# A change to a kernel

A Trainium2 kernel in Tile for eight cores. Each change is traced through the code before it is run; then its result is given, and at the end why.

## The inputs

From the reference program:

~~~python
D_MODEL = 1024
BATCH = 1
SEQ = 1024
DEPTH = 2
MIX_WIDTH = D_MODEL
A_WIDTH = MIX_WIDTH // 2
B_WIDTH = MIX_WIDTH - A_WIDTH
A_HEADS = 8
A_HEAD_DIM = A_WIDTH // A_HEADS
B_HEADS = 8
CHUNK = 128
CONV_WIDTH = 3
IN_COLS = 2 * A_WIDTH + 3 * B_WIDTH
POOL_WINDOWS = (2, 4, 8, 16)
POOL_GROUPS = len(POOL_WINDOWS)
POOL_GROUP_DIM = D_MODEL // POOL_GROUPS
N_GROUPS = 4
EXPERTS_PER_GROUP = 8
N_EXPERTS = N_GROUPS * EXPERTS_PER_GROUP
TOP_K = 2
D_EXPERT = D_MODEL // 2
DISPATCH_BLOCK = 128
EPS = 1e-6
N_EVEN = (DEPTH + 1) // 2
N_ODD = DEPTH // 2
kernel_name = "hybrid_sgu_conv_pool_hmoe_adaln"
_drawn_inputs = setup_float32
def setup_float32(seed: int = 0) -> dict:
    key = jax.random.key(0)
    ks = jax.random.split(key, 24)
    D = D_MODEL
    def nrm(k, shape, scale):
        return jax.random.normal(k, shape, jnp.float32) * scale
    gate_offset = jnp.concatenate([jnp.zeros((2 * D,), jnp.float32), jnp.ones((D,), jnp.float32),
                                   jnp.zeros((2 * D,), jnp.float32), jnp.ones((D,), jnp.float32)])
    return {
        "x": nrm(ks[0], (BATCH, SEQ, D), 1.0),
        "c": nrm(ks[1], (BATCH, D), 1.0),
        "w_ada": nrm(ks[2], (DEPTH, D, 6 * D), 0.25 * D ** -0.5),
        "b_ada": nrm(ks[3], (DEPTH, 6 * D), 0.02) + gate_offset,
        "norm_mix_g": 1.0 + nrm(ks[4], (DEPTH, D), 0.02),
        "norm_ffn_g": 1.0 + nrm(ks[5], (DEPTH, D), 0.02),
        "w_in_even": nrm(ks[6], (N_EVEN, D, IN_COLS), D ** -0.5),
        "sgu_norm_g": 1.0 + nrm(ks[7], (N_EVEN, A_WIDTH), 0.02),
        "w_spatial": nrm(ks[8], (N_EVEN, A_HEADS, CHUNK, CHUNK), CHUNK ** -0.5),
        "b_spatial": 1.0 + nrm(ks[9], (N_EVEN, A_HEADS, CHUNK), 0.02),
        "conv_w": nrm(ks[10], (N_EVEN, CONV_WIDTH, B_WIDTH), CONV_WIDTH ** -0.5),
        "w_out_even": nrm(ks[11], (N_EVEN, MIX_WIDTH, D), MIX_WIDTH ** -0.5),
        "w_pool": nrm(ks[12], (N_ODD, POOL_GROUPS, POOL_GROUP_DIM, POOL_GROUP_DIM), POOL_GROUP_DIM ** -0.5),
        "pool_scale": 1.0 + nrm(ks[13], (N_ODD, D), 0.02),
        "w_group_router": nrm(ks[14], (DEPTH, D, N_GROUPS), D ** -0.5),
        "b_group_router": nrm(ks[15], (DEPTH, N_GROUPS), 0.01),
        "w_expert_router": nrm(ks[16], (DEPTH, D, N_EXPERTS), D ** -0.5),
        "b_expert_router": nrm(ks[17], (DEPTH, N_EXPERTS), 0.01),
        "moe_w_gate": nrm(ks[18], (DEPTH, N_EXPERTS, D, D_EXPERT), D ** -0.5),
        "moe_w_up": nrm(ks[19], (DEPTH, N_EXPERTS, D, D_EXPERT), D ** -0.5),
        "moe_w_down": nrm(ks[20], (DEPTH, N_EXPERTS, D_EXPERT, D), D_EXPERT ** -0.5),
        "final_norm_g": 1.0 + nrm(ks[21], (D,), 0.02),
    }
def setup_float32(seed=0):
    import zlib
    import numpy as np
    out = dict(_drawn_inputs(seed))
    spreads = {}
    factors = {'sgu_norm_g': 8.575,
     'pool_scale': 10.155,
     'b_group_router': 26.301,
     'b_expert_router': 11.318,
     'final_norm_g': 7.581,
     'norm_ffn_g': 3.132,
     'b_spatial': 4.304}
    for name, (base, spread) in spreads.items():
        noise = np.random.default_rng([zlib.crc32(name.encode()), seed]).standard_normal(out[name].shape)
        drawn = base * np.exp(spread * noise) if base else spread * noise
        out[name] = __import__('jax').numpy.asarray(drawn.astype(out[name].dtype))
    for name, factor in factors.items():
        out[name] = (out[name] * factor).astype(out[name].dtype)
    return out
def setup_inputs():
    return {k: jnp.asarray(v).astype(jnp.bfloat16) for k, v in setup_float32(0).items()}
~~~

## The kernel

This version passes the check below. Parts that the changes do not touch are left out, as marked.

~~~python
import numpy as np
import concourse.bass as bass
from concourse import mybir
from concourse import masks
from contextlib import ExitStack, nullcontext
BF = mybir.dt.bfloat16
F16 = mybir.dt.float16
F32 = mybir.dt.float32
U32 = mybir.dt.uint32
I32 = mybir.dt.int32
ALU = mybir.AluOpType
ACTF = mybir.ActivationFunctionType
AX = mybir.AxisListType
# ... lines 14 to 18 left out
W0 = 24
# ... lines 20 to 42 left out
def kernel(tc, ins, outs):
    nc = tc.nc
    V, A, P, T, SP = nc.vector, nc.scalar, nc.gpsimd, nc.tensor, nc.sync
# ... lines 46 to 52 left out
    with ExitStack() as es:
        cp = es.enter_context(tc.sbuf_pool(name="const", bufs=1))
        wp = es.enter_context(tc.sbuf_pool(name="wts", bufs=11))
        sp = es.enter_context(tc.sbuf_pool(name="work", bufs=1))
        rp = es.enter_context(tc.sbuf_pool(name="rot", bufs=2))
        dp = es.enter_context(tc.tile_pool(name="dram", bufs=1, space=bass.MemoryType.DRAM))
        pp = es.enter_context(tc.psum_pool(name="psum", bufs=6))
        pa_pool = es.enter_context(tc.psum_pool(name="psacc", bufs=1))
        def ps(shape, dt=F32):
            return pp.tile(shape, dt, name="ps", tag="ps")
        def after(inst, *earlier):
            for e_ in earlier:
                tc.add_manual_dep(inst.ins, e_.ins.name,
                                  mybir.DependencyInfo(mybir.DependencyClass.Sync, mybir.DependencyReason.DATA), reason="load order")
# ... lines 67 to 86 left out
        ident32 = cp.tile([128, 128], F32, name="ident32")
# ... lines 88 to 95 left out
        P.affine_select(out=tri[:], in_=onesb[:], pattern=[[1, 128]], compare_op=ALU.is_gt, fill=0.0, base=0, channel_multiplier=-1)
        caus = cp.tile([128, 128], BF, name="caus")
        P.affine_select(out=caus[:], in_=onesb[:], pattern=[[1, 128]], compare_op=ALU.is_ge, fill=0.0, base=0, channel_multiplier=-1)
# ... lines 99 to 113 left out
        epsc = cp.tile([128, 1], F32, name="epsc")
# ... lines 115 to 118 left out
        junk = cp.tile([128, 1], F32, name="junk")
        c2 = cp.tile([32, 128], BF, name="c2")
        P.dma_start(out=c2[16:28, :], in_=ins["conv_w"][0].rearrange("w (k p) -> (w k) p", p=128))
        P.dma_start(out=c2[28:32, :], in_=ins["sgu_norm_g"][0].rearrange("(k p) -> k p", p=128))
        P.dma_start(out=c2[0:8, :], in_=ins["pool_scale"][0].rearrange("(k p) -> k p", p=128))
        P.dma_start(out=c2[8:16, :], in_=ins["final_norm_g"][:].rearrange("(k p) -> k p", p=128))
        wsp = sp.tile([128, 8, 128], BF, name="wsp", tag="yr3")
        P.dma_start(out=wsp[:], in_=ins["w_spatial"][0].rearrange("h t s -> t h s"))
        ctab = cp.tile([128, 65], F32, name="ctab")
        P.dma_start(out=ctab[:], in_=table[bass.ds(pid, 1), :].rearrange("a f -> (a f)").partition_broadcast(128))
# ... lines 129 to 139 left out
        def modulation(l, w, *dep):
            p_ = ps([128, 6, 2])
            for j in range(6):
                for k in range(8):
                    mm = T.matmul(p_[:, j, :], w[j // 3][:, k, (j % 3) * 128:(j % 3 + 1) * 128], chl[:, k, :], start=k == 0, stop=k == 7)
                    after(mm, *dep)
            mine = sp.tile([128, 6], F32, name="modmine%d" % l)
            red = V.tensor_reduce(mine[:], p_[:], AX.X, ALU.add)
            return red, mine
        def exchange_mod(every, mine):
            with tc.collective(replica_groups=GROUPS, shared_outs=[every[:]], sems=1) as cc:
                (recv,) = cc.sems
                inc = cc.remote_dma_broadcast_einops(every[:], mine[:], remote_sem=recv, repeat="R p f -> S p R f")
                cc.wait_inc(recv, inc, acquire=[every[:]])
        def finish_mod(l, every):
# ... lines 155 to 160 left out
            return dict(last=last, Am=Am, Bm=mod[:, 0:8], gm=mod[:, 16:24], Af=Af, Bf=mod[:, 24:32], gf=mod[:, 40:48])
        e0 = sp.tile([128, 8, 6], F32, name="modall0")
        red0, mm0 = modulation(0, wa0)
# ... lines 164 to 166 left out
        xT = sp.tile([128, 8, 130], F32, name="xT", tag="xT")
        p1 = ps([128, 8, 128], BF)
        p2 = ps([128, 8, 2], BF)
# ... lines 170 to 173 left out
        A.copy(xT[:, :, 2:130], p1[:])
        x_there = V.tensor_copy(xT[:, :, 0:2], p2[:])
# ... lines 176 to 181 left out
        wa1 = [wchunk(ins["w_ada"][1, :, i * 384:(i + 1) * 384].rearrange("(k p) f -> p k f", p=128)) for i in range(2)]
        def small(out_, in_):
            after(P.dma_start(out=out_, in_=in_), red0)
        wr = [cp.tile([128, 8, 36], BF, name="wr%d" % l) for l in range(2)]
        br = [cp.tile([1, 36], BF, name="br%d" % l) for l in range(2)]
        def load_router(l, dep):
            for out_, in_ in ((wr[l][:, :, 0:32], ins["w_expert_router"][l].rearrange("(k p) e -> p k e", p=128)),
                              (wr[l][:, :, 32:36], ins["w_group_router"][l].rearrange("(k p) e -> p k e", p=128)),
                              (br[l][:, 0:32], ins["b_expert_router"][l:l + 1, :]), (br[l][:, 32:36], ins["b_group_router"][l:l + 1, :])):
                after(P.dma_start(out=out_, in_=in_), dep)
# ... lines 192 to 197 left out
        p_ = ps([128, 128], BF)
# ... lines 199 to 202 left out
        m0 = finish_mod(0, e0)
        def rstd_of(x, n):
            sq = sp.tile([128, 8, n], BF, name="sq", tag="sq")
            A.activation(sq[:, 0:6], x[:, 0:6], ACTF.Square)
            P.tensor_tensor(sq[:, 6:8], x[:, 6:8], x[:, 6:8], ALU.mult)
            pm = ps([128, n])
            for b in range(8):
                T.matmul(pm[:], onesk[:], sq[:, b, :], start=b == 0, stop=b == 7)
            rstd = sp.tile([128, n], F32, name="rstd", tag="rstd")
            A.activation(rstd[:], pm[:], ACTF.Sqrt, bias=epsc[:])
            V.reciprocal(rstd[:], rstd[:])
            return rstd
        def rstd_tok(sq, nb):
            pm = ps([128, 1])
            for b in range(8):
                T.matmul(pm[:], sq[:, b, :], onesk[:, 0:1], start=b == 0, stop=b == 7)
            r = sp.tile([128, 1], F32, name="rtok", tag="rtok")
# ... lines 220 to 245 stand in the diff
        def row_of(dgs, out_):
            for hf in range(2):
                pt = ps([128, 512])
                for n in range(2):
                    T.matmul(pt[:], onesb[:], dgs[n][:, 4 * hf:4 * hf + 4].rearrange("p a b -> p (a b)"), start=n == 0, stop=n == 1)
                A.copy(out_[:, 512 * hf:512 * hf + 512], pt[:])
        def router_consts(l, m, *dep):
            w32 = sp.tile([128, 8, 36], F32, name="w32", tag="w32")
            after(A.copy(w32[:], wr[l][:]), *dep)
            pw = ps([1, 36])
            T.matmul(pw[:], onesb[0:1, 0:1], br[l][:], start=True, stop=False)
            for k in range(8):
                T.matmul(pw[:], m["Bf"][:, k:k + 1], w32[:, k, :], start=False, stop=k == 7)
            wrow = sp.tile([1, 36], F32, name="wrow", tag="wrow")
            A.copy(wrow[:], pw[:])
            return w32, wrow
        def router_row(wrow):
            pw2 = ps([128, 36])
            T.matmul(pw2[:], ones32[:].to_broadcast([1, 128]), wrow[:], start=True, stop=True)
            wb = sp.tile([128, 36], F32, name="wb", tag="wb")
            A.copy(wb[:], pw2[:])
            return wb
# ... lines 268 to 275 stand in the diff
        xr0 = sp.tile([128, 8, 130], F32, name="xr0", tag="big0")
        hs = [sp.tile([128, 8, 130], BF, name="h%d" % i, tag="h%s" % ("hi", "lo")[i]) for i in range(2)]
        for hf in range(2):
            bs = slice(4 * hf, 4 * hf + 4)
            V.tensor_tensor(xr0[:, bs], xT[:, bs], rstd0[:].unsqueeze(1).to_broadcast([128, 4, 130]), ALU.mult)
        for hf in range(4):
            bs = slice(2 * hf, 2 * hf + 2)
            for b in range(2 * hf, 2 * hf + 2):
                A.activation(hs[0][:, b, :], xr0[:, b, :], ACTF.Identity, bias=m0["Bm"][:, b:b + 1], scale=m0["Am"][:, b:b + 1])
                V.tensor_scalar(xr0[:, b, :], xr0[:, b, :], m0["Am"][:, b:b + 1], m0["Bm"][:, b:b + 1], ALU.mult, ALU.add)
            V.tensor_tensor(hs[1][:, bs], xr0[:, bs], hs[0][:, bs], ALU.subtract)
        pv = ps([128, 8, 64])
        for k in range(8):
# ... lines 289 to 304 stand in the diff
            for g in range(4 // per):
                p_ = ps([128, per, n])
                for mm in range(per):
                    m = g * per + mm
                    for k in range(8):
                        for s in range(2):
                            T.matmul(p_[:, mm, :], w_in[cidx][:, k, m * 128:(m + 1) * 128], hs[s][:, k, lo:130],
                                     start=k == 0 and s == 0, stop=k == 7 and s == 1)
                tiles.append(p_)
# ... lines 314 to 316 left out
        p_ = ps([128, 32], BF)
# ... lines 318 to 320 left out
        p1 = ps([128, 8, 128], BF)
        for h in range(8):
            T.transpose(p1[:, h, :], wsp[:, h, :], identb[:])
        V.tensor_tensor(wT[:], p1[:], caus[:].unsqueeze(1).to_broadcast([128, 8, 128]), ALU.mult)
        pc = dmajor(3, 130, 0)
        z = sp.tile([128, 4, 130], F32, name="z", tag="xe")
        for g in range(2):
            A.copy(z[:, 2 * g:2 * g + 2, :], pc[g][:])
        px = dmajor(4, 130, 0)
        for g in range(2):
            V.tensor_tensor(z[:, 2 * g:2 * g + 2, :], z[:, 2 * g:2 * g + 2, :], px[g][:], ALU.mult)
        V.tensor_scalar(z[:, :, 0:2], z[:, :, 0:2], flag, None, ALU.mult)
        cv = sp.tile([128, 4, 128], F32, name="cv", tag="cvt")
        for b in range(4):
            V.tensor_scalar(cv[:, b, :], z[:, b, 0:128], col2[:, 16 + b:17 + b], None, ALU.mult)
# ... lines 336 to 343 stand in the diff
            T.matmul(o, vh[:, hd, :], wT[:, hd, :], start=True, stop=False)
            T.matmul(o, vl[:, hd, :], wT[:, hd, :], start=False, stop=True)
# ... lines 346 to 352 stand in the diff
        P.tensor_tensor(yl[:, 0:4], y32[:, 0:4], yh[:, 0:4], ALU.subtract)
        (pb,) = dmajor(2, 128, 2)
        ylast = V.tensor_tensor(y32[:, 4:8, :], cv[:], pb[:], ALU.mult)
        A.copy(yh[:, 4:8], y32[:, 4:8])
        V.tensor_tensor(yl[:, 4:8], y32[:, 4:8], yh[:, 4:8], ALU.subtract)
        after(V.tensor_copy(sel[:].rearrange("p a b -> p (a b)"), sel32[:]), ylast)
# ... lines 359 to 365 stand in the diff
            for kh in range(2):
                for hf in range(2):
                    if kh == 1 and hf == 0:
# ... lines 369 to 374 stand in the diff
                            for yy in (yh, yl):
                                T.matmul(pxm[hf][:, mm, :], w_out[hf][:, k, mm * 128:(mm + 1) * 128], yy[:, k, :],
                                         start=kh == 0 and mm == 0 and k == 0 and yy is yh, stop=kh == 1 and k == 7 and yy is yl, skip_group_check=True)
        for hf in range(2):
            for mm in range(4):
                m = hf * 4 + mm
                V.scalar_tensor_tensor(xm[:, m, :], pxm[hf][:, mm, :], m0["gm"][:, m:m + 1], xT[:, m, 2:130], ALU.mult, ALU.add)
# ... lines 382 to 384 left out
                    ins["moe_w_down"][l, e].rearrange("(k p) f -> p k f", p=128))
        def load_expert(l, e, i):
            return wchunk(expert_src(l, e)[i], *hold.get((l, 3 * e + i), ()))
        def load_stream(l, e, i):
            src = expert_src(l, e)[i]
# ... lines 390 to 396 stand in the diff
            Mw = M
            if not first:
                V.tensor_scalar(inw[:], pq[:], float(W), None, ALU.is_lt)
                Mw = sp.tile([128, 8, 4], BF, name="Mw", tag="Mw")
                V.tensor_tensor(Mw[:], M[:], inw[:], ALU.mult)
            ppos = ps([128, 8, 4])
            T.matmul(ppos[:], tri[:], Mw[:], start=True, stop=False)
            for j in range(7):
                T.matmul(ppos[:, j + 1:8, :], onesb[:], Mw[:, j:j + 1, :].to_broadcast([128, 7 - j, 4]), start=False, stop=j == 6)
            pm = sp.tile([128, 8, 4], F32, name="pm", tag="pm")
            V.scalar_tensor_tensor(pm[:], ppos[:], 1.0, Mw[:], ALU.add, ALU.mult)
            tks, xr, gs, SC, Ss = [], [], [], [], []
            def rows_of():
                if first:
                    V.tensor_scalar(inw[:], pq[:], float(W), None, ALU.is_lt)
                rc = sp.tile([128, 8, 4], F32, name="rc", tag="rc")
                V.tensor_scalar(rc[:], pq[:], 12.0, 84.0, ALU.is_ge, ALU.mult)
                V.tensor_tensor(rc[:], rc[:], pq[:], ALU.add)
                V.scalar_tensor_tensor(rc[:], inw[:], -1000.0, rc[:], ALU.mult, ALU.add)
                V.scalar_tensor_tensor(tg[:, :, :, 3], rc[:], 1000.0, tile12[:], ALU.add, ALU.add)
            def gates_of(e):
                ptk = ps([128, 3])
# ... lines 419 to 422 left out
                g_ = sp.tile([128, 1], F32, name="gs", tag="gs%d" % e)
                V.tensor_scalar(g_[:], tk[:, 0:1], tk[:, 1:2], 1.0 / HID_SCALE, ALU.add, ALU.mult)
                sc = sp.tile([128, 192], F16, name="sc", tag="sc%d" % e)
                V.tensor_scalar(sc[:], iota_r[:], tk[:, 2:3], None, ALU.is_equal)
                gs.append(g_)
                SC.append(sc)
            for e in range(4):
                S = rp.tile([128, 8, 128], F16, name="S", tag="S")
                Ss.append(S)
                for j in range(8):
                    (P if j >= 6 and e == 0 else V).tensor_scalar(S[:, j, :], iota_s[:], pm[:, j, e:e + 1], None, ALU.is_equal)
                pix = ps([128, 1])
                for j in range(8):
                    T.matmul(pix[:], S[:, j, :], tg[:, j, e, 0:1], start=j == 0, stop=j == 7)
                ix = sp.tile([128, 1], U32, name="ix", tag="ix%d" % e)
                V.tensor_copy(ix[:], pix[:])
                if e == 0:
                    ready()
                xr_ = rp.tile([128, 1024], F16, name="xr", tag="xr%d" % (e % 2))
                P.indirect_dma_start(out=xr_[:], out_offset=None, in_=hd[:],
                                     in_offset=bass.IndirectOffsetOnAxis(ap=ix[:, 0:1], axis=0))
                xr.append(xr_)
                if e == 0:
                    if first:
                        late_masks()
                    rows_of()
                if l == 0 and first and e == 3:
# ... lines 450 to 453 left out
            U = sp.tile([96, 2, 4, 128], F16, name="U", tag="U")
            def rows_back():
                pqo = ps([128, 32])
                T.matmul(pqo[:], tri[:], Mo[:], start=True, stop=True)
                qo = sp.tile([128, 32], BF, name="qo", tag="qo")
                V.scalar_tensor_tensor(qo[:], pqo[:], 1.0, Mo[:], ALU.add, ALU.mult)
                pqt = ps([32, 128], BF)
# ... lines 461 to 464 left out
            def rows_back2(qt):
                pQ = ps([96, 4, 128])
                for e in range(4):
                    T.matmul(pQ[:, e, :], sel[:, e, :], qt[:], start=True, stop=True)
                for b in range(2):
                    V.tensor_scalar(U[:, b], pQ[:], cmpq[:, b:b + 1], None, ALU.is_equal)
                if W == 16:
                    V.tensor_scalar(qmask[:], pQ[:], 16.5, None, ALU.is_lt)
# ... lines 473 to 479 stand in the diff
                incs = []
                def transposes(e):
                    pt = ps([128, 8, 128], F16)
                    for k in range(8):
                        T.transpose(pt[:, k, :], xr[e][:, k * 128:(k + 1) * 128], ident16[:])
                    xg = rp.tile([128, 8, 128], F16, name="xg", tag="xg")
                    A.copy(xg[:, 0:4], pt[:, 0:4])
                    st[e]["got"] = got = V.tensor_copy(xg[:, 4:8], pt[:, 4:8])
                    if first and e == 0:
                        for i in range(6 if l == 0 else 9, 12):
                            hold[(l, i)] = (got,)
                    st[e]["xg"] = xg
                def proj(e, i):
                    w_ = weights(l, e, i)
                    p_ = ps([128, 4, 128])
                    xg = st[e]["xg"]
                    for f in range(4):
                        for k in range(8):
                            T.matmul(p_[:, f, :], w_[:, k, f * 128:(f + 1) * 128], xg[:, k, :], start=k == 0, stop=k == 7)
                    if i == 0:
                        sa = rp.tile([128, 4, 128], F32, name="sa", tag="sa")
                        silu = A.activation(sa[:], p_[:], ACTF.Silu)
                        if l == 0 and first and e == 2:
                            after(SP.dma_start(out=wpl[:], in_=ins["w_pool"][0].rearrange("g (k p) e -> p g k e", p=128)), st[e]["got"])
                        st[e]["sa"] = sa
                        if l == 0 and first and e == 3:
                            hold[(1, 0)] = (silu,)
                    else:
                        hid = rp.tile([128, 4, 128], F16, name="hid", tag="hid")
                        for hf in range(2):
                            V.scalar_tensor_tensor(hid[:, 2 * hf:2 * hf + 2], st[e]["sa"][:, 2 * hf:2 * hf + 2], HID_SCALE,
                                                   p_[:, 2 * hf:2 * hf + 2], ALU.mult, ALU.mult)
                        st[e]["hid"] = hid
                def down(e):
                    wd = weights(l, e, 2)
                    hid = st[e]["hid"]
                    y16 = rp.tile([128, 1024], F16, name="y16", tag="y16")
                    for hf in range(2):
# ... lines 518 to 527 stand in the diff
                    ys = rp.tile([96, 2, 1024], F16, name="ys", tag="ys")
                    for hf in range(2):
                        for b in range(2):
                            pc_ = ps([96, 512])
                            T.matmul(pc_[:], SC[e][:, b * 96:(b + 1) * 96], y16[:, hf * 512:(hf + 1) * 512], start=True, stop=True)
                            if b == 0:
                                A.copy(ys[:, b, hf * 512:(hf + 1) * 512], pc_[:])
                            else:
                                last = V.tensor_copy(ys[:, b, hf * 512:(hf + 1) * 512], pc_[:])
                    incs.append(cc.remote_dma_broadcast_einops(recv[e][:], ys[:], remote_sem=cc.sems[e],
                                                               rearrange="R (S a) b f -> S (R a) b f", sizes=dict(a=12)))
# ... lines 539 to 548 stand in the diff
                qt = rows_back()
                proj(0, 1)
                rows_back2(qt)
                for e in range(1, 4):
                    proj(e, 0)
                    down(e - 1)
# ... lines 555 to 558 left out
                    if e == 1 and first and l == 0:
                        second_layer_consts(3, st[2]["got"])
                    if e == 2 and first and l == 0:
                        second_layer_consts(1, st[3]["got"])
                down(3)
                if first:
                    unpack(0)
                last_ys = send(3)
                if between is not None:
                    between()
                    tc.mark_branch_hint_location("more%d" % l, engines=[PE])
                    if l == 0:
                        second_layer_consts(2)
# ... lines 572 to 589 stand in the diff
                    A.activation(xA[:, b, :], xm[:, b, :], ACTF.Copy, scale=m["Af"][:, b:b + 1])
                else:
                    (P if b in (1, 3) else V).tensor_scalar(xA[:, b, :], xm[:, b, :], m["Af"][:, b:b + 1], None, ALU.mult)
                if b % 2 == 1:
                    A.activation(sq[:, b - 1:b + 1], xm[:, b - 1:b + 1], ACTF.Square)
            mine = sp.tile([128, 1024], F16, name="mine", tag="mine")
            hd = dp.tile([1024, 1024], F16, name="hd%d" % l)
            ga = sp.tile([128, 8, 32], F32, name="ga", tag="ga")
            shared = [hd[:], ga[:]]
            cstack = ExitStack()
            if extra is not None:
                shared.append(extra[0][:])
            cc = cstack.enter_context(tc.collective(replica_groups=GROUPS, shared_outs=shared, sems=4))
            cstack.enter_context(tc.manual_schedule(engines={POOL}))
            xts = [ps([128, 4, 128]) for _ in range(2)]
            pr = ps([128, 36])
            for b in range(8):
                T.transpose(xts[b // 4][:, b % 4, :], xA[:, b, :], ident32[:])
                T.matmul(pr[:], xA[:, b, :], w32[:, b, :], start=b == 0, stop=b == 7)
                if b == 5:
                    rt = rstd_tok(sq, 8)
            A.activation(junk[:], rt[:], ACTF.Exp, scale=0.0)
            for hf in range(2):
                V.scalar_tensor_tensor(mine[:, 512 * hf:512 * hf + 512], xts[hf][:].rearrange("p a b -> p (a b)"), rt[:],
                                       bbc[:, 512 * hf:512 * hf + 512], ALU.mult, ALU.add)
            ih0 = cc.remote_dma_broadcast_einops(hd[:, 0:512], mine[:, 0:512], remote_sem=cc.sems[0], repeat="R p f -> S (R p) f")
            logits = V.scalar_tensor_tensor(lg[:, 0:36], pr[:], rt[:], wb[:], ALU.mult, ALU.add)
# ... lines 617 to 624 left out
            A.activation(eg[:], lg[:, 32:36], ACTF.Exp, bias=ngm[:])
# ... lines 626 to 630 left out
            V.tensor_tensor(em[:], lg[:, 0:32].rearrange("p (g e) -> p g e", g=4), pen[:].unsqueeze(2).to_broadcast([128, 4, 8]), ALU.add)
# ... lines 632 to 639 left out
            A.activation(ed[:], e8[:, 1:2], ACTF.Exp, bias=ngm2[:])
            V.max_index(j8[:], e8[:], emf)
            V.tensor_copy(jf[:], j8[:, 0:2])
            V.tensor_reduce(gsum[:], eg[:], AX.X, ALU.add)
            den = sp.tile([128, 1], F32, name="den", tag="den")
            V.scalar_tensor_tensor(den[:], ed[:], 1.0, gsum[:], ALU.add, ALU.mult)
            g1 = sp.tile([128, 1], F32, name="g1", tag="g1")
            g2 = sp.tile([128, 1], F32, name="g2", tag="g2")
            V.reciprocal(g1[:], den[:])
# ... lines 649 to 653 left out
            gates = V.tensor_tensor(gd[:], gd[:], gd2[:], ALU.add)
            A.activation(junk[:], ed[:], ACTF.Silu, scale=0.0)
            if l == 0:
                for i in range(5, 6):
                    hold[(l, i)] = (gates,)
            if extra is not None:
                e1_, mm1_ = extra[0], extra[1](logits)
                ie = cc.remote_dma_broadcast_einops(e1_[:], mm1_[:], remote_sem=cc.sems[3], repeat="R p f -> S p R f")
            ig = cc.remote_dma_broadcast_einops(ga[:], gd[:], remote_sem=cc.sems[1], repeat="R p f -> S p R f")
            ih1 = cc.remote_dma_broadcast_einops(hd[:, 512:1024], mine[:, 512:1024], remote_sem=cc.sems[2], repeat="R p f -> S (R p) f")
            cc.wait_inc(cc.sems[1], ig, acquire=[ga[:]])
            def ready():
                cc.wait_inc(cc.sems[0], ih0, acquire=[hd[:, 0:512]])
                cc.wait_inc(cc.sems[2], ih1, acquire=[hd[:, 512:1024]])
                if extra is not None:
                    cc.wait_inc(cc.sems[3], ie, acquire=[e1_[:]])
                cstack.close()
            M = sp.tile([128, 8, 4], BF, name="M", tag="M")
            V.tensor_scalar(M[:], ga[:, :, bass.ds(pid * 4, 4)], 0.0, None, ALU.is_gt)
            Mo = sp.tile([128, 32], BF, name="Mo", tag="Mo")
            def late_masks():
                gmy = sp.tile([128, 8, 4], F32, name="gmy", tag="gmy")
                V.tensor_copy(gmy[:], ga[:, :, bass.ds(pid * 4, 4)])
# ... lines 677 to 683 stand in the diff
            box = []
            def check_counts():
                V.tensor_scalar(Mall[:], ga[:], 0.0, None, ALU.is_gt)
                pcn = ps([128, 8, 32])
                T.matmul(pcn[:], onesb[:], Mall[:], start=True, stop=True)
                V.tensor_reduce(cn[:, 0:1], pcn[:].rearrange("p a b -> p (a b)"), AX.X, ALU.max)
                ce = sp.tile([128, 32], F32, name="ce", tag="ce")
                V.tensor_reduce(ce[:], pcn[:].rearrange("p j e -> p e j"), AX.X, ALU.add)
                V.tensor_reduce(cn[:, 1:2], ce[:], AX.X, ALU.max)
                V.tensor_scalar(cn[:, 0:1], cn[:, 0:1], W0 + 0.5, None, ALU.is_gt)
                V.scalar_tensor_tensor(cn[:, 2:3], cn[:, 1:2], 128.5, cn[:, 0:1], ALU.is_gt, ALU.add)
# ... lines 695 to 701 stand in the diff
                T.matmul(pq[:], tri[:], Mall[:], start=True, stop=True)
                pf = ps([128, 8, 32])
# ... lines 704 to 710 stand in the diff
                V.tensor_tensor(left[:], left[:], lq[:], ALU.max)
                V.tensor_tensor(Mall[:], left[:], Mall[:], ALU.mult)
                V.tensor_copy(M[:], Mall[:, :, bass.ds(pid * 4, 4)])
                V.tensor_copy(Mo[:], Mall[:, bass.ds(pid, 1), :].rearrange("p a e -> p (a e)"))
                pcn2 = ps([128, 8, 32])
                T.matmul(pcn2[:], onesb[:], Mall[:], start=True, stop=True)
                V.tensor_reduce(cn[:, 0:1], pcn2[:].rearrange("p a b -> p (a b)"), AX.X, ALU.max)
                V.tensor_scalar(lq[:, 0, 0:8], iota_e[:, 0:8], 16.0, cn[:, 0:1], ALU.mult, ALU.is_lt)
                V.tensor_reduce(cn[:, 1:2], lq[:, 0, 0:8], AX.X, ALU.add)
# ... lines 720 to 736 stand in the diff
        def second_layer_consts(part, *dep):
            if part == 0:
                m1.update(finish_mod(1, e1))
# ... lines 740 to 746 stand in the diff
                m1["mc"] = m1["bbc"], m1["w32"], router_row(m1["wrow"])
                return
            m1["dg"] = row_diag(m1["Bf"], dep, P)
            band = cp.tile([128, 4, 128], BF, name="band")
            bandh = cp.tile([128, 4, 16], BF, name="bandh")
            dg = sp.tile([128, 4, 16], F32, name="dg")
            after(V.reciprocal(dg[:], ctab[:, 0:64].rearrange("p (g t) -> p g t", g=4)), *dep)
            Aw = cp.tile([128, 8], F32, name="Aw")
            act52 = cp.tile([128, 52], F32, name="act52")
            gps = cp.tile([128, 8], F32, name="gps")
            after(V.tensor_tensor(gps[:], m1["gm"], col2[:, 0:8], ALU.mult), *dep)
            for g, w in enumerate((2, 4, 8, 16)):
                after(P.affine_select(out=band[:, g, :], in_=caus[:], pattern=[[-1, 128]], compare_op=ALU.is_ge, fill=0.0, base=w - 1, channel_multiplier=1), *dep)
                after(P.affine_select(out=bandh[:, g, :], in_=onesb[:, 0:16], pattern=[[-1, 16]], compare_op=ALU.is_ge, fill=0.0, base=w - 129, channel_multiplier=1), *dep)
                after(P.tensor_scalar(Aw[:, 2 * g:2 * g + 2], m1["Am"][:, 2 * g:2 * g + 2], 1.0 / w, None, ALU.mult), *dep)
                for i in range(2):
                    b, o = 2 * g + i, HO[g] + i * HW[g]
                    P.tensor_scalar(act52[:, o:o + HW[g]], onesb[:, 0:HW[g]], Aw[:, b:b + 1], flag, ALU.mult, ALU.mult)
            for g, w in enumerate((2, 4, 8, 16)):
                V.scalar_tensor_tensor(band[:, g, 16:128], identb[:, 16:128], -float(w), band[:, g, 16:128], ALU.mult, ALU.add)
                V.tensor_tensor(dg[:, g, :], dg[:, g, :], identb[:, 0:16], ALU.mult)
                V.scalar_tensor_tensor(band[:, g, 0:16], dg[:, g, :], -float(w), band[:, g, 0:16], ALU.mult, ALU.add)
# ... lines 769 to 783 stand in the diff
                b, o = 2 * g + i, HO[g] + i * HW[g]
                for n, tok in enumerate(toks):
                    T.matmul(ph[:, o:o + HW[g]], tok[:, b, :], m1["bandh"][:, g, 0:HW[g]], start=n == 0, stop=n == 1)
        halm = sp.tile([128, 52], F32, name="halm")
        halsend = A.copy(halm[:], ph[:])
        hal = sp.tile([128, 8, 52], F32, name="hal")
        with tc.collective(replica_groups=GROUPS, shared_outs=[hal[:]], sems=1) as cc:
            inc = cc.remote_dma_broadcast_einops(hal[:], halm[:], remote_sem=cc.sems[0], repeat="R p f -> S p R f")
# ... lines 792 to 794 left out
        for g in (2, 3, 0, 1):
            pb_ = ps([128, 2, 128])
            for i in range(2):
                for n, tok in enumerate(toks):
                    T.matmul(pb_[:, i, :], tok[:, 2 * g + i, :], m1["band"][:, g, :], start=n == 0, stop=n == 1)
            for i in range(2):
# ... lines 801 to 811 stand in the diff
        pxm = [pa_pool.tile([128, 4, 128], F32, name="pxm%d" % i, tag="pacc%d" % i) for i in range(2)]
        for g in (2, 3, 0, 1):
            for mm in range(2):
                n = 0
                for k in range(2):
                    for yy in (plh, pll):
                        T.matmul(pxm[g // 2][:, 2 * (g % 2) + mm, :], wpl[:, g, k, mm * 128:(mm + 1) * 128], yy[:, 2 * g + k, :],
                                 start=g % 2 == 0 and mm == 0 and n == 0, stop=False, skip_group_check=True)
                        n += 1
        for g in (2, 3, 0, 1):
            w = HW[g]
            for mm in range(2):
                for k in range(2):
                    o = HO[g] + k * w
                    for yy in hxs:
                        T.matmul(pxm[g // 2][:, 2 * (g % 2) + mm, 0:w], wpl[:, g, k, mm * 128:(mm + 1) * 128], yy[:, o:o + w],
                                 start=False, stop=True, skip_group_check=True)
            if g % 2 == 1:
                gg = g - 1
                fx = pxm[g // 2][:].rearrange("p (g i) t -> p g i t", g=2)[:, :, :, 0:16]
# ... lines 832 to 844 stand in the diff
            incs = [cc.remote_dma_broadcast_einops(oh[i][:], omine[:, i * 512:(i + 1) * 512], remote_sem=cc.sems[i], repeat="R p f -> S p R f") for i in range(2)]
            for i in range(2):
                cc.wait_inc(cc.sems[i], incs[i], acquire=[oh[i][:]])
        for i in range(2):
            (SP if i == 0 else A).dma_start(out=out[0, :, i * 512:(i + 1) * 512].rearrange("(r p) d -> p r d", p=128), in_=oh[i][:])
~~~

## The check

Each version is built for the chip and then run in the instruction-level simulator with its race detector on. The run must end, and the outputs must be finite and agree with the reference within bounds. A version can fail by a data race, a semaphore race, a deadlock, NaN or inf, wrong values, a read of memory that it has not written, or a refusal by the build. The simulator fills memory that was never written with NaN and refuses most reads of bytes that still belong to an earlier tile. Tile gives a tile its slot at its first write; tiles of one tag take their slots in the order in which the code first writes them, while other ready work may be reordered; a deadlock over slots is found when the kernel is built.

## Change 1, to the kernel above

~~~diff
--- before.py
+++ after.py
@@ -220,26 +220,13 @@
             A.activation(r[:], pm[:], ACTF.Sqrt, bias=epsc[:])
             V.reciprocal(r[:], r[:])
             return r
-        def squares(x):
-            sq = sp.tile([128, 8, 128], BF, name="sq", tag="sq")
-            for b in range(0, 8, 2):
-                A.activation(sq[:, b:b + 2], x[:, b:b + 2], ACTF.Square)
-            return sq
-        def to_tokens(x):
-            pts = []
-            for hf in range(2):
-                pt = ps([128, 4, 128])
-                for b in range(4):
-                    T.transpose(pt[:, b, :], x[:, 4 * hf + b, :], ident32[:])
-                pts.append(pt)
-            return pts
-        def row_diag(cols, dep=(), eng=None):
+        def row_diag(cols, dep=(), eng=None, tag="S"):
             ch = sp.tile([128, 8, 2], BF, name="rowc", tag="rowc")
             after(V.tensor_copy(ch[:, :, 0], cols), *dep)
             V.tensor_tensor(ch[:, :, 1], cols, ch[:, :, 0], ALU.subtract)
             dgs = []
             for n in range(2):
-                dg_ = rp.tile([128, 8, 128], BF, name="rowd", tag="S")
+                dg_ = rp.tile([128, 8, 128], BF, name="rowd", tag=tag)
                 (eng or V).tensor_tensor(dg_[:], identb[:].unsqueeze(1).to_broadcast([128, 8, 128]), ch[:, :, n].unsqueeze(2).to_broadcast([128, 8, 128]), ALU.mult)
                 dgs.append(dg_)
             return dgs
@@ -268,8 +255,8 @@
         def hilo(h, shape, dt, nm):
             hi = sp.tile(shape, dt, name=nm + "hi", tag=("v" if nm == "v" else "h") + "hi")
             lo = sp.tile(shape, dt, name=nm + "lo", tag=("v" if nm == "v" else "h") + "lo")
-            A.copy(hi[:], h[:])
-            V.tensor_tensor(lo[:], h[:], hi[:], ALU.subtract)
+            A.copy(hi[:], h)
+            V.tensor_tensor(lo[:], h, hi[:], ALU.subtract)
             return hi, lo
         A.activation(junk[:], cs[:, 0:1], ACTF.Sqrt, scale=0.0, bias=epsc[:])
         rstd0 = rstd_of(xT[:], 130)
@@ -289,16 +276,19 @@
             for s in range(2):
                 T.matmul(pv[:].rearrange("p h d -> p (h d)"), hs[s][:, k, 2:130], w_in[1][:, k, :],
                          start=k == 0 and s == 0, stop=k == 7 and s == 1)
-        vsq = sp.tile([128, 8, 64], F32, name="vsq", tag="m2k_a")
-        A.activation(vsq[:], pv[:], ACTF.Square)
+        mixt = sp.tile([128, 2, 512], F32, name="mixt", tag="mixt")
+        vsq = mixt[:, 0, :].rearrange("p (h d) -> p h d", h=8)
+        A.activation(vsq, pv[:], ACTF.Square)
         vss = sp.tile([128, 8], F32, name="vss")
-        V.tensor_reduce(vss[:], vsq[:], AX.X, ALU.add)
+        V.tensor_reduce(vss[:], vsq, AX.X, ALU.add)
         vrs = sp.tile([128, 8], F32, name="vrs")
         A.activation(vrs[:], vss[:], ACTF.Sqrt, scale=1.0 / 64.0, bias=epsc[:])
         V.reciprocal(vrs[:], vrs[:])
-        vn = sp.tile([128, 8, 64], F32, name="vn", tag="m2k_b")
-        V.tensor_tensor(vn[:], pv[:], vrs[:].unsqueeze(2).to_broadcast([128, 8, 64]), ALU.mult)
+        vn = mixt[:, 1, :].rearrange("p (h d) -> p h d", h=8)
+        V.tensor_tensor(vn, pv[:], vrs[:].unsqueeze(2).to_broadcast([128, 8, 64]), ALU.mult)
         vh, vl = hilo(vn, [128, 8, 64], BF, "v")
+        dg0 = row_diag(m0["Bf"])
+        dgf0 = row_diag(m0["gf"], tag="xg")
         def dmajor(cidx, n, lo):
             tiles = []
             per = 4 if n == 128 else 2
@@ -336,8 +326,8 @@
             V.scalar_tensor_tensor(cv[:, b, :], z[:, b, 1:129], col2[:, 20 + b:21 + b], cv[:, b, :], ALU.mult, ALU.add)
             V.scalar_tensor_tensor(cv[:, b, :], z[:, b, 2:130], col2[:, 24 + b:25 + b], cv[:, b, :], ALU.mult, ALU.add)
         (pu,) = dmajor(0, 128, 2)
-        u = sp.tile([128, 4, 128], F32, name="u", tag="m2k_a")
-        A.copy(u[:], pu[:])
+        u = mixt[:, 0, :].rearrange("p (h d) -> p h d", h=4)
+        A.copy(u, pu[:])
         psv = ps([128, 4, 128])
         for hd in range(8):
             o = psv[(hd % 2) * 64:(hd % 2) * 64 + 64, hd // 2, :]
@@ -346,7 +336,7 @@
         y32 = sp.tile([128, 8, 128], F32, name="y32", tag="big1")
         for b in range(4):
             V.scalar_tensor_tensor(y32[:, b, :], psv[:, b, :], col2[:, 28 + b:29 + b], bsp[:, b, :], ALU.mult, ALU.add)
-        V.tensor_tensor(y32[:, 0:4, :], y32[:, 0:4, :], u[:], ALU.mult)
+        V.tensor_tensor(y32[:, 0:4, :], y32[:, 0:4, :], u, ALU.mult)
         yh = sp.tile([128, 8, 128], BF, name="yh", tag="mine")
         yl = sp.tile([128, 8, 128], BF, name="yl", tag="yr0")
         A.copy(yh[:, 0:4], y32[:, 0:4])
@@ -359,7 +349,7 @@
         load_router(1, ylast)
         after(P.dma_start(out=gfin[:], in_=ins["final_norm_g"][:].partition_broadcast(128)), ylast)
         bbc0 = sp.tile([128, 1024], F32, name="bbc", tag="wf")
-        dg0 = row_diag(m0["Bf"], (ylast,), P)
+        gfr0 = sp.tile([128, 1024], F32, name="gfr", tag="big1")
         xm = sp.tile([128, 8, 128], F32, name="xm0", tag="xm")
         pxm = [pa_pool.tile([128, 4, 128], F32, name="pxm%d" % i, tag="pacc%d" % i) for i in range(2)]
         with tc.manual_schedule(engines={PE}):
@@ -369,6 +359,7 @@
                         w32_0, wrow0 = router_consts(0, m0, ylast)
                     if kh == 1 and hf == 1:
                         row_of(dg0, bbc0)
+                        row_of(dgf0, gfr0)
                         mc0 = bbc0, w32_0, router_row(wrow0)
                     for mm in range(4):
                         for k in range(4 * kh, 4 * kh + 4):
@@ -390,7 +381,7 @@
             t = sp.tile([128, src.shape[1], src.shape[2]], BF, name="wf", tag="wf")
             SP.dma_start(out=t[:], in_=src)
             return t
-        def dispatch_round(l, first, W, M, Mo, hd, ready, xm, m, weights, late_masks=None, between=None, box=None):
+        def dispatch_round(l, first, W, M, Mo, hd, ready, xmt, gfr, weights, late_masks=None, between=None, box=None):
             pq = ps([128, 8, 4])
             T.matmul(pq[:], tri[:], M[:], start=True, stop=True)
             inw = sp.tile([128, 8, 4], F32, name="inw", tag="inw")
@@ -473,7 +464,7 @@
                     V.tensor_tensor(U[:, 1], U[:, 1], qmask[:], ALU.mult)
             recv = [sp.tile([96, 2, 1024], F16, name="yr", tag="yr%d" % e) for e in range(4)]
             if first:
-                pacc = [pa_pool.tile([128, 4, 128], F32, name="pacc%d" % i, tag="pacc%d" % i) for i in range(2)]
+                pacc = [pa_pool.tile([128, 512], F32, name="pacc%d" % i, tag="pacc%d" % i) for i in range(2)]
             with tc.collective(replica_groups=GROUPS, shared_outs=[t[:] for t in recv], sems=4) as cc, \
                     tc.manual_schedule(engines={PE}):
                 st = [dict() for _ in range(4)]
@@ -518,10 +509,7 @@
                         py = ps([128, 512])
                         for f in range(4):
                             T.matmul(py[:], hid[:, f, :], wd[:, f, hf * 512:(hf + 1) * 512], start=f == 0, stop=f == 3)
-                        if hf == 0:
-                            A.activation(y16[:, 0:512], py[:], ACTF.Copy, scale=gs[e][:])
-                        else:
-                            V.tensor_scalar(y16[:, 512:1024], py[:], gs[e][:], None, ALU.mult)
+                        V.scalar_tensor_tensor(y16[:, 512 * hf:512 * hf + 512], py[:], gs[e][:], gfr[:, 512 * hf:512 * hf + 512], ALU.mult, ALU.mult)
                     st[e]["y16"] = y16
                 def send(e):
                     y16 = st[e]["y16"]
@@ -539,10 +527,9 @@
                     return last
                 def unpack(e):
                     cc.wait_inc(cc.sems[e], incs[e], acquire=[recv[e][:]])
-                    for d in range(8):
+                    for hf in range(2):
                         for b in range(2):
-                            T.matmul(pacc[d // 4][:, d % 4, :], recv[e][:, b, d * 128:(d + 1) * 128], U[:, b, e, :],
-                                     start=e == 0 and b == 0 and d % 4 == 0, stop=e == 3 and b == 1, skip_group_check=True)
+                            T.matmul(pacc[hf][:], U[:, b, e, :], recv[e][:, b, hf * 512:(hf + 1) * 512], start=e == 0 and b == 0, stop=e == 3 and b == 1)
                 transposes(0)
                 proj(0, 0)
                 transposes(1)
@@ -572,18 +559,18 @@
                         for i in range(1, 5):
                             hold[(1, i)] = (last_ys, box[1])
                 if not first:
-                    pacc = [ps([128, 4, 128]) for _ in range(2)]
+                    pacc = [ps([128, 512]) for _ in range(2)]
                     unpack(0)
                 for e in range(1, 4):
                     unpack(e)
             if first:
                 return pacc
-            for d in range(8):
-                V.scalar_tensor_tensor(xm[:, d, :], pacc[d // 4][:, d % 4, :], m["gf"][:, d:d + 1], xm[:, d, :], ALU.mult, ALU.add)
+            for hf in range(2):
+                V.tensor_tensor(xmt[:, 512 * hf:512 * hf + 512], pacc[hf][:], xmt[:, 512 * hf:512 * hf + 512], ALU.add)
         hold = {}
         def moe(l, xm, m, mc, extra=None):
             bbc, w32, wb = mc
-            xA = sp.tile([128, 8, 128], F32, name="xA", tag="big0")
+            xA = sp.tile([128, 8, 128], F32, name="xA", tag="big%d" % l)
             sq = sp.tile([128, 8, 128], BF, name="sq", tag="sq")
             for b in range(8):
                 if b in (0, 2, 4):
@@ -677,7 +664,17 @@
                 V.tensor_copy(tg[:, :, :, 1], gmy[:])
                 V.tensor_tensor(tg[:, :, :, 2], gmy[:], tg[:, :, :, 1], ALU.subtract)
                 V.tensor_scalar(Mo[:], gd[:], 0.0, None, ALU.is_gt)
-            xe = sp.tile([128, 8, 128], F32, name="xe%d" % l, tag="xe")
+            if l == 0:
+                gfr = gfr0
+            else:
+                gfr = sp.tile([128, 1024], F32, name="gfr", tag="xT")
+                row_of(m["dgf"], gfr)
+            xmt = sp.tile([128, 1024], F32, name="xmt", tag="mixt")
+            for hf in range(2):
+                pt = ps([128, 4, 128])
+                for b in range(4):
+                    after(T.transpose(pt[:, b, :], xm[:, 4 * hf + b, :], ident32[:]), logits)
+                after(A.copy(xmt[:, 512 * hf:512 * hf + 512], pt[:].rearrange("p a b -> p (a b)")), gates)
             Mall = sp.tile([128, 8, 32], BF, name="Mall", tag="Mall")
             cn = sp.tile([128, 3], F32, name="cn", tag="cn")
             oint = sp.tile([128, 1], I32, name="oint", tag="oint")
@@ -695,7 +692,7 @@
                 done = V.tensor_copy(oint[:], cn[:, 2:3])
                 box.append(nc.values_load(oint[0:1, 0:1], min_val=0, max_val=2, skip_runtime_bounds_check_because="a sum of two comparisons"))
                 box.append(done)
-            pacc = dispatch_round(l, True, W0, M, Mo, hd, ready, xm, m, load_expert, late_masks, check_counts, box)
+            pacc = dispatch_round(l, True, W0, M, Mo, hd, ready, xmt, gfr, load_expert, late_masks, check_counts, box)
             ov = box[0]
             with tc.If(ov > 0, preferred_fallthrough_block=True, label="more%d" % l):
                 pq = ps([128, 8, 32])
@@ -704,7 +701,7 @@
                 T.matmul(pf[:], tri[:], Mall[:], start=True, stop=False)
                 for j in range(7):
                     T.matmul(pf[:, j + 1:8, :], onesb[:], Mall[:, j:j + 1, :].to_broadcast([128, 7 - j, 32]), start=False, stop=j == 6)
-                left = sp.tile([128, 8, 32], F32, name="left", tag="big0")
+                left = sp.tile([128, 8, 32], F32, name="left", tag="hhi")
                 lq = sp.tile([128, 8, 32], F32, name="lq", tag="sq")
                 V.tensor_scalar(left[:], pq[:], W0 - 0.5, None, ALU.is_gt)
                 V.tensor_scalar(lq[:], pf[:], 127.5, None, ALU.is_gt)
@@ -720,17 +717,24 @@
                 V.tensor_copy(oint[:], cn[:, 1:2])
                 nr = nc.values_load(oint[0:1, 0:1], min_val=0, max_val=8, skip_runtime_bounds_check_because="a sum of eight comparisons")
                 with tc.For_i(0, nr, 1) as _r:
-                    dispatch_round(l, False, 16, M, Mo, hd, lambda: None, xm, m, load_stream)
+                    dispatch_round(l, False, 16, M, Mo, hd, lambda: None, xmt, gfr, load_stream)
                     for X, n in ((M, 32), (Mo, 32)):
                         pz = ps([128, 32])
                         fl = X[:].rearrange("p a b -> p (a b)") if X is M else X[:]
                         T.matmul(pz[:], tri[:], fl, start=True, stop=True)
                         V.scalar_tensor_tensor(fl, pz[:], 15.5, fl, ALU.is_gt, ALU.mult)
-            for d in range(8):
-                V.scalar_tensor_tensor(xe[:, d, :], pacc[d // 4][:, d % 4, :], m["gf"][:, d:d + 1], xm[:, d, :], ALU.mult, ALU.add)
-                if d == 0:
-                    A.activation(junk[:], xe[:, 0, 0:1], ACTF.Sqrt, scale=0.0, bias=epsc[:])
-            return xe
+            A.activation(junk[:], epsc[:], ACTF.Sqrt, scale=0.0, bias=epsc[:])
+            sq = sp.tile([128, 1024], BF, name="sqt", tag="sq")
+            ss = sp.tile([128, 2], F32, name="ss", tag="ss")
+            for hf in range(2):
+                cols = slice(512 * hf, 512 * hf + 512)
+                V.tensor_tensor(xmt[:, cols], pacc[hf][:], xmt[:, cols], ALU.add)
+                A.activation(sq[:, cols], xmt[:, cols], ACTF.Square, accum_out=ss[:, hf:hf + 1])
+            rt = sp.tile([128, 1], F32, name="rtok", tag="rtok")
+            V.tensor_tensor(rt[:], ss[:, 0:1], ss[:, 1:2], ALU.add)
+            A.activation(rt[:], rt[:], ACTF.Sqrt, scale=1.0 / 1024.0, bias=epsc[:])
+            V.reciprocal(rt[:], rt[:])
+            return xmt, rt
         HW = (1, 3, 7, 15)
         HO = (0, 2, 8, 22)
         m1 = {}
@@ -740,7 +744,7 @@
                 return
             if part == 1:
                 m1["w32"], m1["wrow"] = router_consts(1, m1, *dep)
-                m1["bbc"] = sp.tile([128, 1024], F32, name="bbc", tag="big1")
+                m1["bbc"] = sp.tile([128, 1024], F32, name="bbc", tag="big0")
                 row_of(m1["dg"], m1["bbc"])
                 return
             if part == 2:
@@ -769,15 +773,13 @@
             m1.update(band=band, bandh=bandh, Aw=Aw, act52=act52, gps=gps)
         wpl = sp.tile([128, 4, 2, 256], BF, name="wpl", tag="xT")
         e1 = sp.tile([128, 8, 6], F32, name="modall1")
-        xe = moe(0, xm, m0, mc0, extra=(e1, lambda g: modulation(1, wa1, g)[1]))
+        xet, rt1 = moe(0, xm, m0, mc0, extra=(e1, lambda g: modulation(1, wa1, g)[1]))
         toks = [sp.tile([128, 8, 128], BF, name="tok%d" % i, tag="h%s" % ("hi", "lo")[i]) for i in range(2)]
-        sq1 = squares(xe)
-        rt1 = rstd_tok(sq1, 8)
-        xts = to_tokens(xe)
         for hf in (1, 0):
             bs = slice(4 * hf, 4 * hf + 4)
-            A.activation(toks[0][:, bs], xts[hf][:], ACTF.Copy, scale=rt1[:])
-            V.scalar_tensor_tensor(toks[1][:, bs], xts[hf][:], rt1[:], toks[0][:, bs], ALU.mult, ALU.subtract)
+            src = xet[:, 512 * hf:512 * hf + 512].rearrange("p (a b) -> p a b", a=4)
+            A.activation(toks[0][:, bs], src, ACTF.Copy, scale=rt1[:])
+            V.scalar_tensor_tensor(toks[1][:, bs], src, rt1[:], toks[0][:, bs], ALU.mult, ALU.subtract)
         ph = ps([128, 52])
         for g in range(4):
             for i in range(2):
@@ -801,11 +803,18 @@
                 b = 2 * g + i
                 A.activation(plh[:, b, :], pb_[:, i, :], ACTF.Copy, scale=m1["Aw"][:, b:b + 1])
                 V.scalar_tensor_tensor(pll[:, b, :], pb_[:, i, :], m1["Aw"][:, b:b + 1], plh[:, b, :], ALU.mult, ALU.subtract)
+        xe = sp.tile([128, 8, 128], F32, name="xe", tag="xe")
+        for hf in (1, 0):
+            pt = ps([128, 4, 128])
+            for b in range(4):
+                T.transpose(pt[:, b, :], xet[:, (4 * hf + b) * 128:(4 * hf + b + 1) * 128], ident32[:])
+            A.copy(xe[:, 4 * hf:4 * hf + 4], pt[:])
         hx = sp.tile([128, 52], F32, name="hx")
         hxs = [sp.tile([128, 52], BF, name="hx%d" % i) for i in range(2)]
         got_halo = V.tensor_tensor(hx[:], hal[:, bass.ds(prev, 1), :].rearrange("p o f -> p (o f)"), m1["act52"][:], ALU.mult)
         for i in range(5, 9):
             hold[(1, i)] = (got_halo,)
+        m1["dgf"] = row_diag(m1["gf"], (got_halo,), P)
         V.tensor_copy(hxs[0][:], hx[:])
         V.tensor_tensor(hxs[1][:], hx[:], hxs[0][:], ALU.subtract)
         xm1 = sp.tile([128, 8, 128], F32, name="xm1", tag="xm")
@@ -832,13 +841,10 @@
                 V.tensor_tensor(fx, fx, ctab[:, gg * 16:gg * 16 + 32].rearrange("p (g t) -> p g t", g=2).unsqueeze(2).to_broadcast([128, 2, 2, 16]), ALU.mult)
                 for m in range(2 * gg, 2 * gg + 4):
                     V.scalar_tensor_tensor(xm1[:, m, :], pxm[g // 2][:, m % 4, :], m1["gps"][:, m:m + 1], xe[:, m, :], ALU.mult, ALU.add)
-        xf = moe(1, xm1, m1, m1["mc"])
-        sqf = squares(xf)
-        rtf = rstd_tok(sqf, 8)
-        xts = to_tokens(xf)
+        xft, rtf = moe(1, xm1, m1, m1["mc"])
         omine = sp.tile([128, 1024], BF, name="omine", tag="mine")
         for hf in range(2):
-            V.scalar_tensor_tensor(omine[:, 512 * hf:512 * hf + 512], xts[hf][:].rearrange("p a b -> p (a b)"), rtf[:],
+            V.scalar_tensor_tensor(omine[:, 512 * hf:512 * hf + 512], xft[:, 512 * hf:512 * hf + 512], rtf[:],
                                    gfin[:, 512 * hf:512 * hf + 512], ALU.mult, ALU.mult)
         oh = [wp.tile([128, 8, 512], BF, name="oh", tag="w") for _ in range(2)]
         with tc.collective(replica_groups=GROUPS, shared_outs=[t[:] for t in oh], sems=2) as cc:
~~~

### Trace

1. The hunks in order.
- `squares` and `to_tokens` go. `row_diag` gains `tag="S"`.
- `hilo` takes an access pattern `h` instead of a tile.
- `mixt` [128,2,512] F32 replaces tags `m2k_a`/`m2k_b` and holds `vsq`, `vn` and `u`. `dg0` moves early, and `dgf0` uses tag `xg`.
- `gfr0` takes tag `big1`, and `row_of(dgf0, gfr0)` runs in the PE-ordered mixer.
- `dispatch_round` takes `xmt, gfr`. `pacc` becomes [128,512].
- `down` multiplies by `gfr`. `unpack` swaps its operands.
- The later rounds add into `xmt`. `xA` gets tag `big%d`.
- `moe` builds `gfr` (l=1, tag `xT`) and `xmt` (tag `mixt`) with six-slot `ps` tiles. `left` moves to `hhi`.
- The end of `moe` computes the sum of squares with `accum_out`, tile `ss`, tag `rtok`.
- `bbc` of layer 1 moves to `big0`.
- The pool reads `xet`; `xe` is made by transposes, and `m1["dgf"]` is added. The final scale reads `xft`.

2. `mixt`. `vsq` fills half 0 and `tensor_reduce` reads it. `vn` fills half 1, and `hilo` reads it with `A.copy(hi[:], h)` and the subtract. Later `u = mixt[:, 0, :].rearrange("p (h d) -> p h d", h=4)` gives [128,4,128], overwriting `vsq`. Does the overwrite race? It is one Tile tile, so the write waits on the reduce as a tracked write-after-read. The shapes 8×64 and 4×128 are both 512. Bytes are 4096 against two of 2048; only `ss` adds space. Space closes.

3. `dg0` and `dgf0`. The rotating pool has two slots per tag. `dg0` takes both `S` slots and `dgf0` both `xg` slots (BF 8×128 = 2048 B, the size of the F16 `xg`). Readers are `row_of(dg0, bbc0)` and `row_of(dgf0, gfr0)`, both traced before the first dispatch `S` or `xg` tile. `rowc` has one slot: `dgf0`'s first write waits for `dg0`'s multiplies, which need only `identb` and `ch`. No cycle arises. `m0["Bf"]` and `m0["gf"]` come from `finish_mod(0, e0)`, traced earlier.

4. `gfr0` in `big1` after `y32`. Could the PE, in fixed order, wait on a copy that waits on the PE? `A.copy(out_, pt)` into `gfr0` needs `y32` released. Its last readers are `A.copy(yh[:, 4:8], y32[:, 4:8])` and the `yl` subtract. The matmuls with kh=1, hf=0 come earlier on the PE and already need `yh[:, 4:8]`. No reader of `y32` waits on `row_of`. The second `row_of` needs two more `ps` slots, which ACT copies free. Closed.

5. Order of the big tags. `big0`: `xr0`, `xA` of layer 0, then `bbc` of layer 1, written in `second_layer_consts(1)` at e=2. `xA`'s last reads are the transposes and router matmuls before dispatch. The old `left` in `big0` would have met a live `bbc`; it now sits in `hhi`. `big1`: `y32`, `gfr0`, `xA` of layer 1. `gfr0`'s last read is in the layer-0 `For_i`, before `moe(1)`. `hhi`: `hs[0]` (2080 B), `left` (1024 B), `toks[0]`, `left`. `toks[0]` is read by the band matmuls before `moe(1)`. None overlaps in life.

6. The expert scale. `V.scalar_tensor_tensor(y16[...], py[:], gs[e][:], gfr[...], ALU.mult, ALU.mult)` has one PSUM tensor and one SBUF tensor, with a [128,1] scalar. The Trainium skill's PSUM page allows one PSUM tensor input on VectorE, so this is legal. Is `gfr` the right row? The diagonal at block b has `gf[p, b]` in column b·128+p; ones times it gives that value in every partition, high and low parts summed. `BATCH = 1`, so every core's tokens share one `gf`, and the expert's core may apply it for the owner. `gf` is near 1, so F16 range is unaffected.

7. `unpack`. `T.matmul(pacc[hf][:], U[:, b, e, :], recv[e][:, b, hf*512:...])`: the stationary operand is [96,128 tokens] and the moving one [96,512 features], giving [128,512], one bank. Trips: e=0, b=0 starts each half in its own bank; e=0, b=1 through e=3, b=0 accumulate; e=3, b=1 stops. The two halves alternate, but each `pacc` tile is its own bank, so neither start clears the other. Every element is written by each matmul. No partial-column start remains, so dropping `skip_group_check` leaves ordinary groups. The non-first rounds use two `ps` tiles as before.

8. `xmt`. Transposes wait for `logits`; the copies wait for `gates`. Could two held `ps` slots block `gates`? After `logits`, `gates` is VectorE and ScalarE arithmetic on `lg`, `eg` and `e8` in the printed lines, with no PSUM producer. Lines 617 to 653 are partly left out. The copies then free the slots, and `pq` follows. `mixt`'s earlier reader is `y32 * u`, long done. `ident32` fp32 transposes place token t's feature 128·(4hf+b)+p at column 512hf+128b+p, matching `pacc[hf]`. Each of the two final adds and the round adds runs once per contribution, so the residual enters once.

9. Layer-1 `gfr`. Slot `xT` holds `xT`, then `wpl`, then `gfr`. `wpl`'s last readers are the pool matmuls, which precede `xm1` and so `moe(1)`. `m1["dgf"]` takes both `S` slots after layer 0's rounds and after `dg`, already read in part 1. It is read by `row_of(m["dgf"], gfr)` before the dispatch `S` tiles. Could POOL's fixed order block here? The GpSimd multiplies are traced before that manual section and wait only for `got_halo` through `ch`. Their operands are all SBUF. The `row_of` matmuls need `ps` slots that `mine`, `logits` and earlier copies free. Closed.

10. End of `moe`. `A.activation(sq[:, cols], ..., ACTF.Square, accum_out=ss[:, hf:hf + 1])`. Who initialises `ss`? The ScalarE tables page of the Trainium skill says the accumulator output adds the fp32 results along the free dim into the engine's accumulator. `ss` is therefore only a destination, written once per half, in F32. Whether the accumulator restarts at each instruction is not stated; a row sum per instruction is its ordinary use, but this stays a small risk. `rt` is then sqrt(sum/1024 + eps) and its reciprocal. `rtok` has one slot: the router's `rt` was last read by `mine`, `logits` and the Silu-side `junk`, all before. `sq` in slot `sq` follows `lq`, whose reads end in the If.

11. Pool side. `src` is [128,4,128] of `xet`, the same layout the removed `xts` had. `toks` halves are both written, order 1 then 0. `xe` is filled by eight transposes and two copies before `xm1` reads `xe[:, m, :]`; its slot held `z`, dead since the conv. `xmt` of layer 1 waits for those transposes and the `toks` ops. `rt1` is read only by `toks`, before `moe(1)` writes `rtok`. Final: `omine` reads `xft`, `rtf` and `gfin`, all SBUF and written, in the right token layout.

12. No fault stands. The riskiest new access is `gfr0` sharing `big1` with `y32` and with layer 1's `xA`; it closes because `y32`'s readers precede kh=1 on the PE, and layer-0 `down` is `gfr0`'s last reader. `accum_out` and the `S`-slot chain are lesser risks. The forecast is a pass.

Verdict before the run: it passes the check (chance of passing: 84 in 100).

### Result

The version passed the check.

## Why change 1 passed

A near version deadlocked:

~~~text
concourse.bass_interp.DeadlockException: Deadlock detected!
Tile S_1951 (needed by I-1889, BassTileConditionalBlock from kernel.py::697) is waiting for a slot of tag 'S' (without tag= or offset=, a tile's tag is its name) of pool 'rot' (bufs=2); all of that tag's slots are held by rowd_1865, rowd_1867.
If the tiles on a line above must be live at the same time, raise bufs= for their tag or give some of them another tag.
Core 0, ins I-2636, InstTensorTensor from kernel.py::731 deadlocked waiting for instruction I-2625, InstTensorTensor from kernel.py::569 to complete in instruction I-2636
[cut]
~~~

From that version to this one:

~~~diff
--- before.py
+++ after.py
@@ -749,5 +749,4 @@
                 return
             if part == 2:
-                m1["dgf"] = row_diag(m1["gf"], dep, P)
                 m1["mc"] = m1["bbc"], m1["w32"], router_row(m1["wrow"])
                 return
@@ -816,4 +815,5 @@
         for i in range(5, 9):
             hold[(1, i)] = (got_halo,)
+        m1["dgf"] = row_diag(m1["gf"], (got_halo,), P)
         V.tensor_copy(hxs[0][:], hx[:])
         V.tensor_tensor(hxs[1][:], hx[:], hxs[0][:], ALU.subtract)
~~~

The easiest break is tag `S` of pool `rot`, which has two slots. `row_diag` writes two `rowd` tiles and fills both. They stay live until `row_of(m["dgf"], gfr)` in `moe(1, ...)`. Between their writes and that read, no other tile may need tag `S` if the read lies behind that tile's work.

Here `m1["dgf"] = row_diag(m1["gf"], (got_halo,), P)` stands after layer 0's `moe` has returned, so the `S` tiles of its first round and its `For_i` rounds come earlier. The read stands before layer 1's `dispatch_round`, so its `S` tiles find the slots released.

The near version made the same tiles in `second_layer_consts(2)`. That call is traced just before layer 0's `tc.If`, whose `dispatch_round` writes `S = rp.tile(...)`. The message says so: `Tile S_1951`, needed by a `BassTileConditionalBlock`, waits while `rowd_1865, rowd_1867` hold all slots. Their reader lies in `moe(1, ...)`, behind that block. The last line of the message, one `InstTensorTensor` waiting for another, is likely `xmt`'s final add waiting for the round's add.

The deciding rule, slots shared by tag and held while their tiles are live, is shown by the message and the code's `bufs=2`; the Trainium skill is not needed. That deadlock gives no program for a chip.

The trace in hindsight. The forecast was right. Step 9 decided it: `dgf` is written "after layer 0's rounds" and read "before the dispatch `S` tiles".

False details:
- Step 9, "wait only for `got_halo` through `ch`": the multiplies also wait for the `S` slots to be released by earlier readers.
- Step 10, "Silu-side `junk`": the `junk` activation that reads `rt` is the `ACTF.Exp` one; the Silu one reads `ed`.

Neither changes the conclusion. Step 12 ranks the `S`-slot chain among "lesser risks", yet the near version broke exactly there.

Step 8 rested partly on left-out lines, and step 10 left the restart of the accumulator open. The pass settles both for the simulator; the chip was not run.

To carry over. When tiles made early for a later layer take a tag shared with a dispatch loop, list every tile of that tag between their write and their last read, conditional and loop bodies included, and compare with `bufs`.
